# A change to a kernel

A Trainium2 kernel in raw Bass. Each change is traced through the code before it is run; then its result is given, and at the end why.

## The inputs

From the reference program:

~~~python
D_MODEL = 1024
BATCH = 1
SEQ = 256
DEPTH = 2
MEM_LEN = 256
POOL_WIDTH = D_MODEL // 2
POOL_GROUPS = 4
POOL_WINDOWS = (2, 4, 8, 16)
POOL_GROUP_IN = POOL_WIDTH // POOL_GROUPS
POOL_GROUP_OUT = D_MODEL // POOL_GROUPS
CONV_WIDTH = D_MODEL // 2
CONV_KERNEL = 31
IN_COLS = POOL_WIDTH + 2 * CONV_WIDTH + 2 * D_MODEL
N_XHEADS = 4
XHEAD_DIM = D_MODEL // N_XHEADS
D_FF = 2816
N_EXPERTS = 8
TOP_K = 2
N_DENSE = (DEPTH + 1) // 2
N_MOE = DEPTH // 2
EPS = 1e-6
kernel_name = "hybrid_pool_conformer_xattn_moe_trunk"
_drawn_inputs = setup_inputs
def setup_inputs(seed: int = 0) -> dict:
    key = jax.random.key(seed)
    ks = iter(jax.random.split(key, 32))
    f32 = jnp.float32
    def w(shape, fan_in):
        return jax.random.normal(next(ks), shape, f32) * (fan_in ** -0.5)
    def gain(shape):
        return 1.0 + 0.01 * jax.random.normal(next(ks), shape, f32)
    def bias(shape):
        return 0.01 * jax.random.normal(next(ks), shape, f32)
    return {
        "x": jax.random.normal(next(ks), (BATCH, SEQ, D_MODEL), f32),
        "mem": jax.random.normal(next(ks), (BATCH, MEM_LEN, D_MODEL), f32),
        "g_mix": gain((DEPTH, D_MODEL)),
        "w_in": w((DEPTH, D_MODEL, IN_COLS), D_MODEL),
        "w_pool": w((DEPTH, POOL_GROUPS, POOL_GROUP_IN, POOL_GROUP_OUT), POOL_GROUP_IN),
        "pool_scale": 1.0 + 0.02 * jax.random.normal(next(ks), (DEPTH, D_MODEL), f32),
        "w_dw": w((DEPTH, CONV_KERNEL, 1, CONV_WIDTH), CONV_KERNEL),
        "b_dw": bias((DEPTH, CONV_WIDTH)),
        "conv_ln_g": gain((DEPTH, CONV_WIDTH)),
        "conv_ln_b": bias((DEPTH, CONV_WIDTH)),
        "w_conv_out": w((DEPTH, CONV_WIDTH, D_MODEL), CONV_WIDTH),
        "w_mix_out": w((DEPTH, D_MODEL, D_MODEL), D_MODEL),
        "g_xattn": gain((DEPTH, D_MODEL)),
        "g_mem": gain((DEPTH, D_MODEL)),
        "w_xq": w((DEPTH, D_MODEL, D_MODEL), D_MODEL),
        "w_xkv": w((DEPTH, D_MODEL, 2 * D_MODEL), D_MODEL),
        "w_xo": w((DEPTH, D_MODEL, D_MODEL), D_MODEL),
        "g_ffn": gain((DEPTH, D_MODEL)),
        "w_ffn_gu": w((N_DENSE, D_MODEL, 2 * D_FF), D_MODEL),
        "w_ffn_down": w((N_DENSE, D_FF, D_MODEL), D_FF),
        "w_router": w((N_MOE, D_MODEL, N_EXPERTS), D_MODEL),
        "b_router": bias((N_MOE, N_EXPERTS)),
        "w_moe_gu": w((N_MOE, N_EXPERTS, D_MODEL, 2 * D_FF), D_MODEL),
        "w_moe_down": w((N_MOE, N_EXPERTS, D_FF, D_MODEL), D_FF),
        "g_final": gain((D_MODEL,)),
    }
def setup_inputs(seed=0):
    import zlib
    import numpy as np
    out = dict(_drawn_inputs(seed))
    spreads = {}
    factors = {'g_mix': 3.067,
     'conv_ln_g': 6.317,
     'conv_ln_b': 4.026,
     'g_xattn': 8.0,
     'g_mem': 8.0,
     'g_final': 185.002,
     'g_ffn': 8.0,
     'b_router': 64.0}
    for name, (base, spread) in spreads.items():
        noise = np.random.default_rng([zlib.crc32(name.encode()), seed]).standard_normal(out[name].shape)
        drawn = base * np.exp(spread * noise) if base else spread * noise
        out[name] = jnp.asarray(drawn.astype(out[name].dtype))
    for name, factor in factors.items():
        out[name] = (out[name] * factor).astype(out[name].dtype)
    return out
~~~

## The kernel

This version passes the check below. Parts that the changes do not touch are left out, as marked.

~~~python
import math
from contextlib import ExitStack
import concourse.bass as bass
from concourse import mybir
F32 = mybir.dt.float32
F32R = mybir.dt.float32r
I32 = mybir.dt.int32
ALU = mybir.AluOpType
ACT = mybir.ActivationFunctionType
X_AXIS = mybir.AxisListType.X
P = 128
EPS = 1e-6
UNIT = 2048
# ... lines 14 to 19 stand in the diff
        self.of = {}
        self.before = {}
        self.last = [None] * 8
    def add(self, label, bank):
        self.used[bank] += 1
        assert label not in self.of, label
        self.of[label] = (bank, self.used[bank])
        self.before[label], self.last[bank] = self.last[bank], label
def stream_plan(depth, n_blocks):
    units = []
    for L in range(depth):
# ... lines 31 to 63 left out
def trunk(nc, x, mem, g_mix, w_in, w_pool, pool_scale, w_dw, b_dw, conv_ln_g, conv_ln_b, w_conv_out,
          w_mix_out, g_xattn, g_mem, w_xq, w_xkv, w_xo, g_ffn, w_ffn_gu, w_ffn_down, w_router,
          b_router, w_moe_gu, w_moe_down, g_final, out):
    DEPTH, D = g_mix.shape
    S = x.shape[1]
    KC = D // P
    NT = S // P
    CW = w_dw.shape[3]
    CC = CW // P
    TAPS = w_dw.shape[1]
# ... lines 74 to 81 left out
    NE = w_moe_gu.shape[1]
    VROWS = 4 * DEPTH * KC + DEPTH * KC + 3 * DEPTH * CC
    assert (D, S, CW, DEPTH, NE) == (1024, 256, 512, 2, 8) and NB * FB == FF and VROWS <= P
    units = stream_plan(DEPTH, NB)
    NA = len(units)
    index = {u: n for n, u in enumerate(units)}
    MW = [1024, 1024, 512, 256]
    MB = len(MW)
# ... lines 90 to 98 left out
    plan = BankPlan()
    plan.add(("vec",), 0)
    def norm_id(kind, L):
        return {"mix": (0, 4), "mem": (1, 1), "xattn": (2, 5), "ffn": (3, 6), "final": (7, 7)}[kind][L]
    def plan_norm(kind, L, at=(4, 5, 6, 7), pieces=range(4)):
# ... lines 104 to 109 stand in the diff
            plan.add((kind, L, j), 2 * j + (kind == "b"))
# ... lines 111 to 122 left out
        elif kind in ("mix", "xo") and j % 2 == 0:
# ... lines 124 to 137 left out
        if (kind, j) == ("v", 1):
# ... lines 139 to 148 stand in the diff
        if (kind, j) == ("v", 3):
# ... lines 150 to 153 left out
        if kind == "gu" and j % 2 == 1:
            plan.add(("hT", L, j // 2), 2)
            if j == 1:
                for t in range(NT):
                    for n in range(2):
# ... lines 159 to 169 stand in the diff
    per = BankPlan()
# ... lines 171 to 192 left out
    with ExitStack() as ctx:
        def sb(name, shape, dt=F32):
            return ctx.enter_context(nc.sbuf_tensor(name, shape, dt))
        def sem(name):
            return ctx.enter_context(nc.semaphore(name))
        bank = [ctx.enter_context(nc.psum_tensor(f"bank{b}", [P, 512], F32)) for b in range(8)]
        bank_full = [sem(f"bank_full{b}") for b in range(8)]
# ... lines 200 to 229 left out
        WH = sb("WH", [P, HL, UNIT], F32R)
        WL = sb("WL", [P, HL, UNIT], F32R)
        xs = sb("xs", [P, NT, D])
        xn = sb("xn", [P, NT, D])
        def share(*users):
            made = []
            for tensors in users:
                with ExitStack() as scope:
                    made += [scope.enter_context(nc.sbuf_tensor(n, s, d)) for n, s, d in tensors]
            names, size = "_".join(t[0] for t in users[0]), max(
# ... lines 240 to 248 stand in the diff
            [("yh", [P, 2, D // 2], F32R), ("yl", [P, 2, D // 2], F32R)])
        hTh, hTl, fin_gain = share([("hTh", [P, 2, S], F32R), ("hTl", [P, 2, S], F32R)],
                                   [("fin_gain", [P, KC, P], F32)])
        XH = sb("XH", [P, KC, S], F32R)
# ... lines 253 to 266 stand in the diff
        PT = XH[:, 0:NT, P:2 * P]
        ident = sb("ident", [P, P])
        upper = sb("upper", [P, P])
        ones = sb("ones", [P, P])
        iota = sb("iota", [P, P])
        vec = sb("vec", [P, VROWS + DEPTH * TAPS * CC])
# ... lines 273 to 275 left out
        mhalf = sb("mhalf", [P, NT])
# ... lines 277 to 291 stand in the diff
        ebase = sb("ebase", [P, NE])
# ... lines 293 to 300 left out
        cnts = sb("cnts", [P, 4])
        n_it = sb("n_it", [1, 1], I32)
        smx = sb("smx", [P, 3, 8])
        GC = {"mix": 0, "xattn": DEPTH * KC, "mem": 2 * DEPTH * KC, "ffn": 3 * DEPTH * KC}
# ... lines 305 to 308 left out
        def gcol(kind, L, c):
            return vec[:, GC[kind] + L * KC + c:GC[kind] + L * KC + c + 1]
# ... lines 311 to 318 left out
        mem_in_s, rows_in, router_in, grow_in, gfin_in = (sem(n) for n in (
            "mem_landed", "rows_in", "router_in", "grow_in", "gfin_in"))
        c_id0, c_id, c_one, c_iota, c_cnt0, c_cnt, c_pad, vec_ready = (sem(n) for n in (
            "const_zeroed", "const_ident", "const_ones", "const_iota", "count_iota", "count_ready",
            "pads_zero", "vec_ready"))
        c_half = sem("const_minus_half")
        sq_done, var_ready, rstd_ready, xn_ready, ht_hi, ht_lo = (sem(n) for n in (
            "sq_done", "var_ready", "rstd_ready", "xn_ready", "ht_hi", "ht_lo"))
# ... lines 327 to 333 left out
        zc_ready, z_ready, z_hi, z_lo, x_add, kT_ready, v_ready, qT_ready = (sem(n) for n in (
            "zc_ready", "z_ready", "z_hi", "z_lo", "x_add", "kT_ready", "v_ready", "qT_ready"))
# ... lines 336 to 354 stand in the diff
            b, k = plan.of[label]
            return bank_full[b], k
# ... lines 357 to 364 left out
        def bk(label):
            return bank[plan.of[label][0]]
        def mbk(label):
            return bank[per.of[label][0]]
# ... lines 369 to 410 left out
        XN = {("mix", 0): 0, ("mem", 0): 1, ("mix", 1): 2, ("ffn", 1): 3}
        def xadd(L, stage, i):
            return 12 * L + {"mix": 0, "xo": 4, "ffn": 8}[stage] + i + 1
        def read(label):
            kind, *r = label
            if kind == "vec":
                return vec_ready, 1
# ... lines 418 to 427 stand in the diff
            if kind in ("mix", "xo", "ffn"):
                return x_add, xadd(L, kind, 2 * r[1] + r[2] if kind != "ffn" else 2 * r[2] + r[1])
            return {
                "a": lambda j: (cu_ready, 2 * L + j + 1),
                "b": lambda j: (sig_b, 2 * L + j + 1),
                "pin": lambda j: (pu_ready, 2 * L + j + 1),
                "gate": lambda j: (gate_ready, 8 * L + j + 1),
                "wpool": lambda b: (zp_ready, 8 * L + 2 * b + 2),
                "k": lambda j: (kT_ready, 4 * L + j + 1),
                "mean": lambda: (cen_ready, L + 1),
                "var": lambda: (cvar, L + 1),
                "cout": lambda b: (zc_ready, 4 * L + b + 1),
                "v": lambda m, t: (v_ready, 4 * L + 2 * m + t + 1),
                "q": lambda j: (qT_ready, 4 * L + j + 1),
                "score": lambda b: (p_exp, 8 * L + 2 * b + 2),
                "pT": lambda h: (pT_ready, 4 * L + h + 1),
                "pv": lambda h: (o_lo, 4 * L + h + 1),
                "gu": lambda b, t: (h_ready, 2 * b + t + 1),
                "hT": lambda b: (hT_lo, b + 1),
            }[kind](*r[1:])
# ... lines 448 to 489 left out
        def gathered(b):
            return bank[GATHER_BANK[b]][:, :].rearrange("p (c s) -> p c s", c=2)[:, :, 0:P]
# ... lines 492 to 584 left out
        for n, (kind, L, j) in enumerate(units):
# ... lines 586 to 589 left out
        for i, (kind, b, q) in enumerate(moe):
# ... lines 591 to 593 left out
        def _(pool):
# ... lines 595 to 610 left out
            for c, w in enumerate(WINDOWS):
                g.tensor_scalar(m16[:, c, :], m16[:, c, :], float(w), None, ALU.min).then_inc(c_cnt0, 1)
            g.iota(ebase[:, :], pattern=[[P, NE]], base=-1, channel_multiplier=0,
# ... lines 614 to 619 stand in the diff
                g.tensor_tensor(rs[:, N, :], vv[:, N, :], mhalf[:, :], ALU.pow).then_inc(rstd_ready, 1)
# ... lines 621 to 672 left out
            def link(ins):
# ... lines 674 to 680 stand in the diff
            link(g.tensor_tensor(COM, COM, slot1, ALU.add))
# ... lines 682 to 721 left out
        def _(act):
# ... lines 723 to 750 left out
            def x_squares(kind, L, stage, m):
                squares(norm_id(kind, L), xs, BY_HALF[2 * m:2 * m + 2],
                        lambda i, t: (x_add, xadd(L, stage, 2 * m + i)))
# ... lines 754 to 769 left out
            for n, (kind, L, j) in enumerate(units):
# ... lines 771 to 831 left out
                if kind == "cout":
                    for b in (2 * j, 2 * j + 1):
# ... lines 834 to 836 left out
                        a.activation(XH[:, 2 * b:2 * b + 2, :], gates[:, 8 + 2 * b:10 + 2 * b, :],
                                     ACT.Copy).then_inc(z_hi, 1)
# ... lines 839 to 849 stand in the diff
                    a.activation(qT[:, 2 * j:2 * j + 2, :],
                                 bk(("q", L, j))[:, :].rearrange("p (c s) -> p c s", c=2),
                                 ACT.Copy).then_inc(qT_ready, 1)
                if (kind, j) == ("q", 3):
                    act.wait_ge(rq_ready, L + 1)
                    for b in range(4):
                        act.wait_ge(nmx_ready, 4 * L + b + 1)
                        for h in range(2):
                            i = 2 * b + h
                            a.activation(prob[:, i, :], bk(("score", L, b))[:, h * S:h * S + S], ACT.Exp,
                                         bias=smx[:, 1, i:i + 1], scale=rq[:, b // 2:b // 2 + 1],
# ... lines 861 to 868 stand in the diff
                        act.wait_ge(*full(("pT", L, h)))
                        a.activation(pT[:, 2 * h:2 * h + 2, :],
                                     bk(("pT", L, h))[:, :].rearrange("p (c s) -> p c s", c=2),
                                     ACT.Copy).then_inc(pT_ready, 1)
                    for h in range(NH):
                        act.wait_ge(*full(("pv", L, h)))
                        a.activation(XH[:, 2 * h:2 * h + 2, :],
# ... lines 876 to 893 stand in the diff
                        act.wait_ge(*full(("gu", L, j // 2, t)))
# ... lines 895 to 902 left out
                if kind == "down" and j < NB - 1:
                    act.wait_ge(*full(("hT", L, j + 1)))
                    a.activation(hTh[:, :, :], bk(("hT", L, j + 1))[:, :].rearrange("p (c s) -> p c s", c=2),
                                 ACT.Copy).then_inc(hT_hi, 1)
                if kind == "down" and j == NB - 1:
                    squares(norm_id("mix", 1), xs, BY_TILE,
                            lambda i, t: (x_add, xadd(0, "ffn", 2 * t + i % 2)))
# ... lines 910 to 916 stand in the diff
            act.wait_ge(nit_ready, 1)
# ... lines 918 to 984 left out
        def _(dve):
# ... lines 986 to 988 left out
            def lo(n):
                dve.wait_ge(hi_ready, n + 1)
                s = raw[n % RING_A] if n < NA else raw[(n - NA) % RING_M]
                w = width(n)
                v.tensor_tensor(WL[:, n % HL, 0:w], s[:, 0:w], WH[:, n % HL, 0:w].bitcast(F32),
                                ALU.subtract).then_inc(lo_ready, 1)
            def norm_var(N):
                dve.wait_ge(sq_done, 4 * N + 4)
                v.scalar_tensor_tensor(vv[:, N, :], ss[:, N, :, 0], EPS, ss[:, N, :, 1], ALU.add,
                                       ALU.add).then_inc(var_ready, 1)
# ... lines 999 to 1049 left out
            for n, (kind, L, j) in enumerate(units):
# ... lines 1051 to 1157 left out
                if (kind, j) == ("v", 3):
                    for h in range(NH):
                        dve.wait_ge(o_hi, 4 * L + h + 1)
                        v.tensor_tensor(XL[:, 2 * h:2 * h + 2, :],
                                        bk(("pv", L, h))[:, :].rearrange("p (c s) -> p c s", c=2),
# ... lines 1163 to 1190 stand in the diff
                        dve.wait_ge(silu_done, 2 * b + t + 1)
# ... lines 1192 to 1214 left out
            def link(ins):
# ... lines 1216 to 1262 stand in the diff
            link(v.tensor_reduce(cnts[:, 0:1], bk(("count",))[:, 0:NE], X_AXIS, ALU.max))
# ... lines 1264 to 1281 stand in the diff
                def lo_m(i):
# ... lines 1283 to 1371 left out
        def _(pe):
            te = nc.tensor
            def claim(label):
                if plan.before[label]:
                    pe.wait_ge(*read(plan.before[label]))
                return bank[plan.of[label][0]]
            def done(ins, label):
                ins.then_inc(bank_full[plan.of[label][0]], 1)
            def mm3(out, ah, al, bh, bl, start, stop, shared=False):
                te.matmul(out, ah, bh, start=start, stop=False, skip_group_check=shared)
                te.matmul(out, ah, bl, start=False, stop=False, skip_group_check=shared)
                return te.matmul(out, al, bh, start=False, stop=stop, skip_group_check=shared)
# ... lines 1384 to 1399 left out
            def x_T(kind, L, stage, m):
                N, pieces = norm_id(kind, L), (2 * m, 2 * m + 1)
                ps = {b: claim(("norm", N, b)) for b in pieces}
                for t in range(NT):
                    pe.wait_ge(x_add, xadd(L, stage, 2 * m + t))
                    for b in pieces:
                        for c in range(2):
                            k = 2 * b + c
                            ins = te.transpose(ps[b][:, c * S + t * P:c * S + t * P + P],
                                               xs[:, t, k * P:k * P + P], ident[:, :])
                        if t == NT - 1:
                            done(ins, ("norm", N, b))
# ... lines 1412 to 1470 left out
            for n, (kind, L, j) in enumerate(units):
# ... lines 1472 to 1515 left out
                elif kind == "q":
# ... lines 1517 to 1525 left out
                    elif j > 1:
                        for c in range(2):
# ... lines 1528 to 1534 stand in the diff
                    wh, wl = split(n)
# ... lines 1536 to 1593 left out
                if (kind, j) == ("v", 3):
# ... lines 1595 to 1604 left out
                    for h in range(NH):
                        pe.wait_ge(pT_ready, 4 * L + h + 1)
                        ps = claim(("pv", L, h))
                        for dd in range(2):
                            for mc in range(2):
                                ins = te.matmul(ps[:, dd * S:dd * S + S],
# ... lines 1611 to 1634 stand in the diff
            done(te.matmul(ps[:, NE:2 * NE], upper[:, :], SEL[:, 1, :], start=False, stop=True), ("rank",))
# ... lines 1636 to 1660 stand in the diff
                back = prev is None
                prev = prev or per.last[per.of[label][0]]
                if not (back and prev[0] == "rowsT"):
                    pe.wait_ge(*mread(prev, back, turn))
# ... lines 1665 to 1671 stand in the diff
                        ps = claim_m(("hT", b, h), turn)
# ... lines 1673 to 1676 left out
                def rows_m(b):
                    pe.wait_ge(xg_in, upto(turn, 16, 16))
                    ps = claim_m(("rowsT", b), turn)
                    for c in range(4):
                        ins = te.transpose(ps[:, c * P:c * P + P], xg[:, (4 * b + c) * P:(4 * b + c) * P + P],
# ... lines 1682 to 1690 stand in the diff
                    pe.wait_ge(lo_ready, upto(turn, NM, NA + i + 1))
# ... lines 1692 to 1707 left out
                    elif kind == "gu":
                        fw, ks = MW[b], KC * 128 // MW[b]
                        if q == 0:
                            claim_m(("g", b, 0), turn)
                            if fw == 512:
# ... lines 1713 to 1726 stand in the diff
                            ins.then_inc(unit_used, 1)
# ... lines 1728 to 1741 stand in the diff
                            ins.then_inc(unit_used, 1)
                    if kind in ("g", "gu") and q == 0 and b:
                        hT_m(b - 1)
                    if (kind, b, q) == ("down", MB - 2, 0):
# ... lines 1746 to 1752 left out
                        else:
# ... lines 1754 to 1760 stand in the diff
            pe.wait_ge(PT_ready, 1)
# ... lines 1762 to 1787 left out
~~~

## The check

Each version is built for the chip and then run in the instruction-level simulator with its race detector on. The run must end, and the outputs must be finite and agree with the reference within bounds. A version can fail by a data race, a semaphore race, a deadlock, NaN or inf, wrong values, a read of memory that it has not written, or a refusal by the build. The simulator fills memory that was never written with NaN and refuses most reads of bytes that still belong to an earlier tile.

## Change 1, to the kernel above

~~~diff
--- before.py
+++ after.py
@@ -14,6 +14,7 @@
 RING_A = 4
 RING_M = 11
 HL = 3
+WARM = 6
 class BankPlan:
     def __init__(self):
         self.used = [0] * 8
@@ -104,6 +105,7 @@
         for b in pieces:
             plan.add(("norm", norm_id(kind, L), b), at[b])
     V_BANK, COUT_BANK, MIX_BANK = (6, 0), 2, (6, 4)
+    XT_BANK = (4, 5, 6, 7, 0)
     plan_norm("mix", 0)
     for (kind, L, j) in units:
         if kind in ("a", "b"):
@@ -139,10 +141,16 @@
             plan.add(("var", L), 5)
         if (kind, j) in (("mix", 2), ("q", 0)):
             plan_norm("xattn", L, (6, 7, 4, 5), (0, 1) if kind == "mix" else (2, 3))
-        if (kind, j) == ("xo", 2):
+        if (kind, L, j) == ("xo", 0, 2):
             plan_norm("ffn", L, pieces=(0, 1))
-        if (kind, L, j) in (("xo", 1, 3), ("gu", 0, 0)):
+        if (kind, L, j) == ("gu", 0, 0):
             plan_norm("ffn", L, pieces=(2, 3))
+        if (kind, L, j) == ("xo", 1, 2):
+            for i in range(2):
+                plan.add(("xT", i), XT_BANK[i])
+        if (kind, L, j) == ("xo", 1, 3):
+            for i in range(2, 5):
+                plan.add(("xT", i), XT_BANK[i])
         if (kind, j) == ("q", 3):
             for b in range(4):
                 plan.add(("score", L, b), 4 + b)
@@ -159,11 +167,10 @@
                         plan.add(("ffn", L, n, t), 4 + 2 * n + t)
         if kind == "down" and j == NB - 1:
             plan_norm("mix", 1)
-    plan.add(("logitsT",), 0)
-    plan.add(("logits",), 5)
+    plan.add(("logits",), 1)
     plan.add(("rank",), 2)
     plan.add(("count",), 3)
-    GATHER_BANK = (0, 1, 5, 6)
+    GATHER_BANK = (1, 6, 7, 4)
     for b in range(4):
         plan.add(("gather", b), GATHER_BANK[b])
     base = list(plan.used)
@@ -240,9 +247,10 @@
                 sum(math.prod(s[1:]) for n, s, d in tensors) for tensors in users)
             sb("home_" + names, [P, size])
             return made
-        MH, ML, hThm, hTlm, early0, early1 = share(
+        MH, ML, hThm, hTlm, early0, early1, xT = share(
             [("MH", [P, KC * S], F32R), ("ML", [P, KC * S], F32R)],
-            [("hThm", [P, D], F32R), ("hTlm", [P, D], F32R), ("early0", [P, D], F32), ("early1", [P, D], F32)])
+            [("hThm", [P, D], F32R), ("hTlm", [P, D], F32R), ("early0", [P, D], F32), ("early1", [P, D], F32)],
+            [("xT", [P, KC, S], F32)])
         SH, SL, ysb, sgm, yh, yl = share(
             [("SH", [P, CC, S], F32R), ("SL", [P, CC, S], F32R)],
             [("ysb", [P, D], F32), ("sgm", [P, D], F32)],
@@ -253,14 +261,11 @@
         XL = sb("XL", [P, KC, S], F32R)
         mTh = MH[:, :].rearrange("p (c s) -> p c s", s=S)
         mTl = ML[:, :].rearrange("p (c s) -> p c s", s=S)
-        xnh = MH[:, :].rearrange("p (t d) -> p t d", t=NT)
-        xnl = ML[:, :].rearrange("p (t d) -> p t d", t=NT)
         sh = sb("sh", [P, 4, FB])
         sg = sh[:, 0:2, :]
         hh = sh[:, 2:4, :]
         gain_rows = sh[:, :, :].rearrange("p a b -> p (a b)")
         PM = sb("PM", [P, NT, P])
-        PMr = hTh[:, 1, :].rearrange("p (t s) -> p t s", t=NT)
         hhm = sh[:, :, :].rearrange("p a b -> p (a b)")
         zeros = hTl[:, :, :].rearrange("p a b -> p (a b)").bitcast(F32)
         early = [early0[:, :], early1[:, :], xn[:, 0, :], xn[:, 1, :]]
@@ -277,15 +282,16 @@
         vv = sb("vv", [P, 8, NT])
         rs = sb("rs", [P, 8, NT])
         wr = sb("wr", [P, KC, NE])
-        wrh = sb("wrh", [P, KC, NE], F32R)
-        wrl = sb("wrl", [P, KC, NE], F32R)
+        wrg = sb("wrg", [P, KC, NE])
         brow = sb("brow", [1, NE])
         bias = sb("bias", [P, NE])
-        lgT = PM[0:NE, :, :].rearrange("p a b -> p (a b)")
         rq = sb("rq", [P, NT])
         unused = sb("unused", [P, 4])
-        lg = sb("lg", [P, 9, NT, NE])
-        LOG, F1, L2, F2, SEL, COM, TMP, PRI, SC = (lg[:, i] for i in range(9))
+        lg = sb("lg", [P, 10, NT, NE])
+        LOG, F1, L2, F2, SEL, COM, TMP, BEATEN, BEATS, RANK = (lg[:, i] for i in range(10))
+        beats = sb("beats", [P, NT, NE, NE])
+        tri = sb("tri", [P, NE, NE])
+        top = sb("top", [P, NE])
         m12 = sb("m12", [P, 8, NT])
         slotT = sb("slotT", [P, NT, 2 * NE + 1])
         cur = sb("cur", [P, 2, NT])
@@ -336,19 +342,20 @@
         mx_ready, nmx_ready, p_exp, rden, p_norm, pT_ready, o_hi, o_lo = (sem(n) for n in (
             "mx_ready", "nmx_ready", "p_exp", "rden", "p_norm", "pT_ready", "o_hi", "o_lo"))
         silu_done, h_ready, hT_hi, hT_lo = (sem(n) for n in ("silu_done", "h_ready", "hT_hi", "hT_lo"))
-        tab_ready, xnh_ready, xnl_ready, wr_hi, wr_lo, route, ex_ready, sel_ready = (sem(n) for n in (
-            "table_ready", "xnh_ready", "xnl_ready", "wr_hi", "wr_lo", "route", "ex_ready", "sel_ready"))
-        zero_ready, rq_ready, lgT_ready = sem("zero_ready"), sem("rq_ready"), sem("lgT_ready")
+        tab_ready, wrg_ready, xT_early, xT_late, route, ex_ready, sel_ready = (sem(n) for n in (
+            "table_ready", "wrg_ready", "xT_early", "xT_late", "route", "ex_ready", "sel_ready"))
+        zero_ready, rq_ready, tri_ready, top_ready, x_gained = (sem(n) for n in (
+            "zero_ready", "rq_ready", "tri_ready", "top_ready", "x_gained"))
         zeros_set, xrows_zero, ebase_set, dispatch, xrows_out, xg_in, gate_pair = (sem(n) for n in (
             "zeros_set", "xrows_zeroed", "expert_bases", "dispatch", "rows_dispatched", "rows_loaded",
             "gate_pair"))
         y_out, y_stored, early_go, early_in, early_add = (sem(n) for n in (
             "y_evicted", "y_stored", "early_go", "early_in", "early_added"))
-        nit_ready, cur_ready, PM_ready, PMr_ready, PT_ready, g_hi, g_lo, y_hi, y_lo, out_ready, stored = (
-            sem(n) for n in ("nit_ready", "cur_ready", "PM_ready", "PMr_ready", "PT_ready", "gather_hi",
+        nit_ready, cur_ready, PM_ready, PM0_ready, PT_ready, g_hi, g_lo, y_hi, y_lo, out_ready, stored = (
+            sem(n) for n in ("nit_ready", "cur_ready", "PM_ready", "PM0_ready", "PT_ready", "gather_hi",
                              "gather_lo", "y_hi", "y_lo", "out_ready", "stored"))
         gained, out_scaled = sem("gained"), sem("out_scaled")
-        ROUTE_DIFF, ROUTE_RANK, ROUTE_COUNT = 10, 13, 16
+        ROUTE_DIFF, ROUTE_RANK, ROUTE_PICK, ROUTE_COUNT = 10, 11, 12, 15
         DISPATCH_STEPS = 20
         POOL_STEPS = 2 + 5 * CC
         def full(label):
@@ -418,10 +425,10 @@
             if kind == "norm":
                 N, b = r
                 return (ht_hi if N == norm_id("mem", 0) else ht_lo), 4 * N + b + 1
-            if kind == "logitsT":
-                return lgT_ready, 1
+            if kind == "xT":
+                return (xT_early, r[0] + 1) if r[0] < 2 else (xT_late, r[0] - 1)
             if kind in ("logits", "rank", "count", "gather"):
-                return {"logits": (sel_ready, 4),
+                return {"logits": (sel_ready, 2),
                         "rank": (route, ROUTE_RANK), "count": (route, ROUTE_COUNT),
                         "gather": (g_lo, r[0] + 1 if r else 0)}[kind]
             L = r[0]
@@ -614,6 +621,10 @@
                    allow_small_or_imprecise_dtypes=True).then_inc(ebase_set, 1)
             g.memset(zeros, 0.0).then_inc(zeros_set, 1)
             g.memset(mhalf[:, :], -0.5).then_inc(c_half, 1)
+            g.memset(tri[:, :, :], 1.0).then_inc(tri_ready, 1)
+            pool.wait_ge(tri_ready, 1)
+            g.affine_select(out=tri[:, :, :], in_=tri[:, :, :], compare_op=ALU.is_gt, fill=0.0, base=0,
+                            pattern=[[-1, NE], [1, NE]], channel_multiplier=0).then_inc(tri_ready, 1)
             pool.wait_ge(c_half, 1)
             def rstd(N):
                 pool.wait_ge(var_ready, N + 1)
@@ -674,7 +685,7 @@
                 dp[0] += 1
                 ins.then_inc(dispatch, 1)
                 pool.wait_ge(dispatch, dp[0])
-            pool.wait_ge(route, ROUTE_RANK)
+            pool.wait_ge(route, ROUTE_PICK)
             pool.wait_ge(ebase_set, 1)
             slot1 = slotT[:, :, 0:NE]
             link(g.tensor_scalar(COM, slot1, float(P) + 0.5, float(NE * P - P), ALU.is_gt, ALU.mult))
@@ -839,11 +850,19 @@
                 if (kind, j) in (("mix", 2), ("q", 0)):
                     norm_hi("xattn", L, (0, 1) if kind == "mix" else (2, 3))
                     x_squares("xattn", L, "mix", kind == "q")
-                if (kind, j) == ("xo", 2):
+                if (kind, L, j) == ("xo", 0, 2):
                     norm_hi("ffn", L, (0, 1))
                     x_squares("ffn", L, "xo", 0)
-                if (kind, L, j) in (("xo", 1, 3), ("gu", 0, 0)):
+                if (kind, L, j) == ("gu", 0, 0):
                     norm_hi("ffn", L, (2, 3))
+                    x_squares("ffn", L, "xo", 1)
+                if (kind, L, j) == ("xo", 1, 2):
+                    x_squares("ffn", L, "xo", 0)
+                    for i in range(2):
+                        act.wait_ge(*full(("xT", i)))
+                        a.activation(xT[:, 2 * i:2 * i + 2, :], bk(("xT", i))[:, :].rearrange("p (c s) -> p c s", c=2),
+                                     ACT.Copy).then_inc(xT_early, 1)
+                if (kind, L, j) == ("xo", 1, 3):
                     x_squares("ffn", L, "xo", 1)
                 if kind == "q":
                     act.wait_ge(*full(("q", L, j)))
@@ -861,8 +880,6 @@
                                          accum_out=smx[:, 2, i:i + 1]).then_inc(p_exp, 1)
                 if (kind, L, j) == ("xo", 1, 0):
                     act.dma_start(gain_rows, g_ffn[1:2, :].to_broadcast([P, D])).then_inc(grow_in, 16)
-                    act.wait_ge(router_in, 16)
-                    a.activation(wrh[:, :, :], wr[:, :, :], ACT.Copy).then_inc(wr_hi, 1)
                 if (kind, j) == ("v", 3):
                     v_copies(L, 1)
                     for h in range(NH):
@@ -876,18 +893,16 @@
                                      bk(("pv", L, h))[:, :].rearrange("p (c s) -> p c s", c=2),
                                      ACT.Copy).then_inc(o_hi, 1)
                 if (kind, L, j) == ("xo", 1, 3):
-                    act.wait_ge(*full(("logitsT",)))
-                    a.activation(lgT[:, :], bk(("logitsT",))[0:NE, 0:S], ACT.Copy).then_inc(lgT_ready, 1)
-                    def xn_hi(t):
-                        act.wait_ge(xn_ready, 2 * XN["ffn", 1] + t + 1)
-                        a.activation(xnh[:, t], xn[:, t], ACT.Copy).then_inc(xnh_ready, 1)
-                    xn_hi(0)
                     hi(NA + 1)
+                    N = norm_id("ffn", 1)
+                    act.wait_ge(rstd_ready, N + 1)
+                    act.wait_ge(x_gained, 4)
+                    for t in range(NT):
+                        a.activation(xn[:, t, :], xn[:, t, :], ACT.Copy, scale=rs[:, N, t:t + 1]).then_inc(xn_ready, 1)
                     act.wait_ge(route, ROUTE_DIFF)
                     a.activation(m12[:, 3, :], m12[:, 2, :], ACT.Exp).then_inc(ex_ready, 1)
                     act.wait_ge(zero_ready, 1)
                     a.activation(cnts[:, 3:4], cnts[:, 2:3], ACT.Silu).then_inc(tab_ready, 1)
-                    xn_hi(1)
                 if kind == "gu" and j % 2 == 1:
                     act.wait_ge(rstd_ready, norm_id("ffn", 0) + 1)
                     for t in range(NT):
@@ -910,7 +925,10 @@
             def gather_hi(banks, at_full):
                 for b in banks:
                     act.wait_ge(*at_full(b))
-                    a.activation(XH[:, 2 * b:2 * b + 2, 0:P], gathered(b), ACT.Copy).then_inc(g_hi, 1)
+                    for c in range(2):
+                        ins = a.activation(XH[:, 2 * b + c, 0:P], gathered(b)[:, c, :], ACT.Copy,
+                                           scale=gcol("ffn", 1, 2 * b + c))
+                    ins.then_inc(g_hi, 1)
             gather_hi(range(4), lambda b: full(("gather", b)))
             act.sem_inc(y_out, 2)
             act.sem_inc(y_stored, 16)
@@ -1163,28 +1181,37 @@
                                         XH[:, 2 * h:2 * h + 2, :].bitcast(F32), ALU.subtract).then_inc(o_lo, 1)
                 if kind == "xo" and j % 2:
                     add_x(L, "xo", "xo", (j // 2,))
-                if (kind, j) == ("xo", 2):
+                if (kind, L, j) == ("xo", 0, 2):
                     norm_lo("ffn", L, (0, 1))
-                if (kind, L, j) == ("xo", 1, 2):
-                    dve.wait_ge(wr_hi, 1)
-                    dve.wait_ge(c_iota, 1)
-                    for t in range(NT):
-                        v.tensor_scalar(PRI[:, t, :], iota[:, 0:NE], -1.0, float(NE + 1), ALU.mult,
-                                        ALU.add).then_inc(sel_ready, 1)
-                    v.memset(cnts[:, 2:3], 0.0).then_inc(zero_ready, 1)
-                    v.tensor_tensor(wrl[:, :, :], wr[:, :, :], wrh[:, :, :].bitcast(F32),
-                                    ALU.subtract).then_inc(wr_lo, 1)
-                if (kind, L, j) in (("xo", 1, 3), ("gu", 0, 0)):
+                if (kind, L, j) == ("gu", 0, 0):
                     norm_lo("ffn", L, (2, 3))
                     norm_var(norm_id("ffn", L))
+                def x_with_gain(m):
+                    for t in range(NT):
+                        dve.wait_ge(sq_done, 4 * norm_id("ffn", 1) + 2 * m + t + 1)
+                        ms = slice(m * 512, m * 512 + 512)
+                        v.tensor_tensor(xn[:, t, ms], xs[:, t, ms], gain_rows[:, ms], ALU.mult).then_inc(x_gained, 1)
+                if (kind, L, j) == ("xo", 1, 2):
+                    dve.wait_ge(c_iota, 1)
+                    v.tensor_scalar(top[:, :], iota[:, 0:NE], -6.0, None, ALU.add).then_inc(top_ready, 1)
+                    v.memset(cnts[:, 2:3], 0.0).then_inc(zero_ready, 1)
+                    dve.wait_ge(router_in, 16)
+                    v.tensor_tensor(wrg[:, :, :], wr[:, :, :],
+                                    vec[:, GC["ffn"] + KC:GC["ffn"] + 2 * KC].unsqueeze(2).to_broadcast([P, KC, NE]),
+                                    ALU.mult).then_inc(wrg_ready, 1)
+                    dve.wait_ge(grow_in, 16)
+                    x_with_gain(0)
                 if (kind, L, j) == ("xo", 1, 3):
-                    N = norm_id("ffn", 1)
-                    dve.wait_ge(rstd_ready, N + 1)
-                    dve.wait_ge(grow_in, 16)
-                    def xn_with_gain(t):
-                        v.scalar_tensor_tensor(xn[:, t, :], xs[:, t, :], rs[:, N, t:t + 1], gain_rows, ALU.mult,
-                                               ALU.mult).then_inc(xn_ready, 1)
-                    xn_with_gain(0)
+                    def xT_copy(i, t, c0, nc_):
+                        dve.wait_ge(*full(("xT", i)))
+                        v.tensor_copy(xT[:, c0:c0 + nc_, t * P:t * P + P],
+                                      bk(("xT", i))[:, 0:nc_ * P].rearrange("p (c s) -> p c s", c=nc_)
+                                      ).then_inc(xT_late, 1)
+                    xT_copy(2, 0, 4, 4)
+                    xT_copy(3, 1, 4, 2)
+                    norm_var(norm_id("ffn", L))
+                    xT_copy(4, 1, 6, 2)
+                    x_with_gain(1)
                 if kind == "gu" and j % 2 == 1:
                     b = j // 2
                     for t in range(NT):
@@ -1216,47 +1243,42 @@
                 rt[0] += 1
                 ins.then_inc(route, 1)
                 dve.wait_ge(route, rt[0])
-            def wide(c):
-                return m12[:, c, :].unsqueeze(2).to_broadcast([P, NT, NE])
+            dve.wait_ge(rstd_ready, norm_id("ffn", 1) + 1)
             dve.wait_ge(*full(("logits",)))
             for t in range(NT):
                 v.scalar_tensor_tensor(LOG[:, t, :], bk(("logits",))[:, t * NE:t * NE + NE],
                                        rs[:, norm_id("ffn", 1), t:t + 1], bias[:, :], ALU.mult,
                                        ALU.add).then_inc(sel_ready, 1)
-            dve.wait_ge(sel_ready, 4)
-            def priorities(src, m):
-                for t in range(NT):
-                    v.scalar_tensor_tensor(SC[:, t, :], src[:, t, :], m12[:, m, t:t + 1], PRI[:, t, :],
-                                           ALU.is_equal, ALU.mult).then_inc(route, 1)
-                rt[0] += NT
+            dve.wait_ge(sel_ready, 2)
+            dve.wait_ge(tri_ready, 2)
+            dve.wait_ge(top_ready, 1)
+            link(v.tensor_tensor(beats[:, :, :, :], LOG.unsqueeze(3).to_broadcast([P, NT, NE, NE]),
+                                 LOG.unsqueeze(2).to_broadcast([P, NT, NE, NE]), ALU.is_ge))
+            link(v.tensor_tensor(beats[:, :, :, :], beats[:, :, :, :],
+                                 tri[:, :, :].unsqueeze(1).to_broadcast([P, NT, NE, NE]), ALU.mult))
+            v.tensor_reduce(BEATEN, beats[:, :, :, :].rearrange("p t a b -> p t b a"), X_AXIS, ALU.add
+                            ).then_inc(route, 1)
+            rt[0] += 1
+            link(v.tensor_reduce(BEATS, beats[:, :, :, :], X_AXIS, ALU.add))
+            link(v.tensor_tensor(RANK, BEATEN, BEATS, ALU.subtract))
+            ranks = top[:, :].unsqueeze(1).to_broadcast([P, NT, NE])
+            v.tensor_tensor(SEL, RANK, ranks, ALU.is_lt).then_inc(sel_ready, 1)
+            link(v.scalar_tensor_tensor(F1, RANK, 2.0, ranks, ALU.add, ALU.is_equal))
             link(v.tensor_reduce(m12[:, 0, :], LOG, X_AXIS, ALU.max))
-            priorities(LOG, 0)
-            dve.wait_ge(route, rt[0])
-            link(v.tensor_reduce(m12[:, 4, :], SC, X_AXIS, ALU.max))
-            link(v.tensor_tensor(F1, SC, wide(4), ALU.is_equal))
             link(v.scalar_tensor_tensor(L2, F1, -3.0e38, LOG, ALU.mult, ALU.add))
             link(v.tensor_reduce(m12[:, 1, :], L2, X_AXIS, ALU.max))
-            priorities(L2, 1)
-            v.tensor_tensor(m12[:, 2, :], m12[:, 1, :], m12[:, 0, :], ALU.subtract).then_inc(route, 1)
-            dve.wait_ge(route, rt[0])
-            rt[0] += 1
+            link(v.tensor_tensor(m12[:, 2, :], m12[:, 1, :], m12[:, 0, :], ALU.subtract))
             assert rt[0] == ROUTE_DIFF
-            link(v.tensor_reduce(m12[:, 5, :], SC, X_AXIS, ALU.max))
-            link(v.tensor_tensor(F2, SC, wide(5), ALU.is_equal))
-            v.tensor_tensor(SEL, F1, F2, ALU.add).then_inc(sel_ready, 1)
-            xn_with_gain(1)
             dve.wait_ge(*full(("rank",)))
             link(v.scalar_tensor_tensor(slotT[:, :, 0:NE],
                                         bk(("rank",))[:, 0:NT * NE].rearrange("p (t e) -> p t e", t=NT), 1.0,
                                         SEL, ALU.add, ALU.mult))
             assert rt[0] == ROUTE_RANK
             for t in range(NT):
-                ins = v.tensor_scalar(PMr[:, t, :], iota[:, :], slotT[:, t, 0:1], None, ALU.is_equal)
-            ins.then_inc(PMr_ready, 1)
-            for t in range(NT):
-                dve.wait_ge(xnh_ready, t + 1)
-                v.tensor_tensor(xnl[:, t], xn[:, t], xnh[:, t].bitcast(F32),
-                                ALU.subtract).then_inc(xnl_ready, 1)
+                v.tensor_scalar(PM[:, t, :], iota[:, :], slotT[:, t, 0:1], rs[:, norm_id("ffn", 1), t:t + 1],
+                                ALU.is_equal, ALU.mult).then_inc(PM0_ready, 1)
+            link(v.scalar_tensor_tensor(F2, RANK, 1.0, ranks, ALU.add, ALU.is_equal))
+            assert rt[0] == ROUTE_PICK
             link(v.tensor_scalar(slotT[:, :, NE:2 * NE], slotT[:, :, 0:NE], -float(P), None, ALU.add))
             link(v.memset(slotT[:, :, 2 * NE:2 * NE + 1], 0.0))
             dve.wait_ge(*full(("count",)))
@@ -1264,18 +1286,22 @@
             assert rt[0] == ROUTE_COUNT
             link(v.tensor_scalar(cnts[:, 1:2], cnts[:, 0:1], float(P), float(NE), ALU.is_gt, ALU.mult))
             v.tensor_scalar(n_it[:, 0:1], cnts[0:1, 1:2], float(NE - 1), None, ALU.add).then_inc(nit_ready, 1)
-            lo(NA + 1)
             def gather_lo(banks, want):
                 for b in banks:
                     dve.wait_ge(g_hi, want(b))
-                    v.tensor_tensor(XL[:, 2 * b:2 * b + 2, 0:P], gathered(b),
-                                    XH[:, 2 * b:2 * b + 2, 0:P].bitcast(F32), ALU.subtract).then_inc(g_lo, 1)
-            gather_lo(range(4), lambda b: b + 1)
+                    for c in range(2):
+                        kk = 2 * b + c
+                        ins = v.scalar_tensor_tensor(XL[:, kk, 0:P], gathered(b)[:, c, :], gcol("ffn", 1, kk),
+                                                     XH[:, kk, 0:P].bitcast(F32), ALU.mult, ALU.subtract)
+                    ins.then_inc(g_lo, 1)
             dve.wait_ge(ex_ready, 1)
             link(v.tensor_scalar(m12[:, 6, :], m12[:, 3, :], 1.0, None, ALU.add))
             v.reciprocal(m12[:, 6, :], m12[:, 6, :]).then_inc(gate_pair, 1)
             dve.wait_ge(gate_pair, 1)
             v.tensor_tensor(m12[:, 7, :], m12[:, 3, :], m12[:, 6, :], ALU.mult).then_inc(gate_pair, 1)
+            gather_lo((0, 1), lambda b: b + 1)
+            lo(NA + 1)
+            gather_lo((2, 3), lambda b: b + 1)
             dve.wait_ge(nit_ready, 1)
             n = dve.value_load(n_it[0:1, 0:1], min_val=NE - 1, max_val=2 * NE - 1)
             def turn_vector(turn, last):
@@ -1528,7 +1554,17 @@
                             q_part(L, j, c, range(KC))
                 elif kind == "xo":
                     token_major(n, kind, L, j, XH, XL, j < 2 and (lambda k: (o_lo, 4 * L + k // 2 + 1)))
-                    if j == 2:
+                    if (L, j) == (1, 2):
+                        for i in range(2):
+                            ps = claim(("xT", i))
+                            for t in range(NT):
+                                pe.wait_ge(x_add, xadd(1, "xo", t))
+                                for c in range(2):
+                                    kk = 2 * i + c
+                                    ins = te.transpose(ps[:, c * S + t * P:c * S + t * P + P],
+                                                       xs[:, t, kk * P:kk * P + P], ident[:, :])
+                            done(ins, ("xT", i))
+                    if (L, j) == (0, 2):
                         x_T("ffn", L, "xo", 0)
                 elif kind == "gu":
                     b = j // 2
@@ -1611,24 +1647,37 @@
                                                 v_sb[:, mc, h * HD + dd * P:h * HD + dd * P + P],
                                                 pT[:, 2 * h + mc, :], start=(mc == 0), stop=(mc == 1))
                         done(ins, ("pv", L, h))
-            N = norm_id("ffn", 1)
-            ps = claim(("logitsT",))
-            def logits_T(chunks):
-                for k in chunks:
-                    pe.wait_ge(ht_lo, 4 * N + k // 2 + 1)
-                    ins = mm3(ps[0:NE, 0:S], wrh[:, k, :], wrl[:, k, :], XH[:, k, :], XL[:, k, :], k == 0,
-                              k == KC - 1)
+            def late_xT(i, t, chunks):
+                ps = claim(("xT", i))
+                for c, kk in enumerate(chunks):
+                    ins = te.transpose(ps[:, c * P:c * P + P], xs[:, t, kk * P:kk * P + P], ident[:, :])
+                done(ins, ("xT", i))
+            def logits(t, chunks):
+                for kk in chunks:
+                    ins = te.matmul(bk(("logits",))[:, t * NE:t * NE + NE], xT[:, kk, t * P:t * P + P], wrg[:, kk, :],
+                                    start=(t, kk) == (0, 0), stop=(t, kk) == (1, KC - 1), skip_group_check=True)
                 return ins
-            pe.wait_ge(wr_lo, 1)
-            logits_T(range(4))
-            x_T("ffn", 1, "xo", 1)
-            done(logits_T(range(4, KC)), ("logitsT",))
-            ps = claim(("logits",))
-            pe.wait_ge(lgT_ready, 1)
-            for t in range(NT):
-                ins = te.transpose(ps[:, t * NE:t * NE + NE], lgT[:, t * P:t * P + P], ident[0:NE, 0:NE])
-            done(ins, ("logits",))
-            pe.wait_ge(sel_ready, 5)
+            pe.wait_ge(x_add, xadd(1, "xo", 2))
+            late_xT(2, 0, range(4, KC))
+            pe.wait_ge(wrg_ready, 1)
+            pe.wait_ge(xT_early, 2)
+            claim(("logits",))
+            logits(0, (0, 1))
+            pe.wait_ge(x_add, xadd(1, "xo", 3))
+            late_xT(3, 1, (4, 5))
+            late_xT(4, 1, (6, 7))
+            logits(0, (2, 3))
+            logits(1, range(4))
+            pe.wait_ge(xT_late, 1)
+            logits(0, range(4, KC))
+            pe.wait_ge(xT_late, 2)
+            logits(1, (4, 5))
+            pe.wait_ge(xT_late, 3)
+            done(logits(1, (6, 7)), ("logits",))
+            for i in range(WARM):
+                te.matmul(bank[4][:, :], XH[:, 0, 0:P], XH[:, 0:2, :].rearrange("p c s -> p (c s)"), start=True,
+                          stop=True)
+            pe.wait_ge(sel_ready, 3)
             ps = claim(("rank",))
             te.matmul(ps[:, 0:NE], upper[:, :], SEL[:, 0, :], start=True, stop=True)
             te.matmul(ps[:, NE:2 * NE], ones[:, :], SEL[:, 0, :], start=True, stop=False)
@@ -1636,25 +1685,18 @@
             ps = claim(("count",))
             te.matmul(ps[:, 0:NE], ones[:, :], SEL[:, 0, :], start=True, stop=False)
             done(te.matmul(ps[:, 0:NE], ones[:, :], SEL[:, 1, :], start=False, stop=True), ("count",))
-            def gather(b, first=False):
-                for c in range(2):
-                    k = 2 * b + c
-                    o = bank[GATHER_BANK[b]][:, c * 2 * P:c * 2 * P + 2 * P].rearrange("p (a s) -> p a s", a=2)
-                    for i, (src, t) in enumerate(((xnh, 0), (xnh, 1), (xnl, 0), (xnl, 1))):
-                        if first and b == 0 and c == 0 and i >= 2:
-                            pe.wait_ge(xnl_ready, t + 1)
-                        ins = te.matmul(o, src[:, t, k * P:k * P + P],
-                                        PMr[:, t, :].unsqueeze(1).to_broadcast([P, 2, P]), start=(i == 0),
-                                        stop=(i == 3))
-                ins.then_inc(bank_full[GATHER_BANK[b]], 1)
-            pe.wait_ge(xnh_ready, NT)
-            pe.wait_ge(PMr_ready, 1)
-            for b in range(4):
-                claim(("gather", b))
-                gather(b, True)
+            def gather(b):
+                ps = claim(("gather", b))
+                for t in range(NT):
+                    pe.wait_ge(PM0_ready, t + 1)
+                    for c in range(2):
+                        kk = 2 * b + c
+                        ins = te.matmul(ps[:, c * 2 * P:c * 2 * P + P], xs[:, t, kk * P:kk * P + P], PM[:, t, :],
+                                        start=(t, c) == (0, 0), stop=(t, c) == (NT - 1, 1), skip_group_check=True)
+                done(ins, ("gather", b))
+            for b in range(3):
+                gather(b)
             pe.wait_ge(nit_ready, 1)
-            for b in (2, 3, 4, 7):
-                pe.wait_ge(*read(plan.last[b]))
             n = pe.value_load(n_it[0:1, 0:1], min_val=NE - 1, max_val=2 * NE - 1)
             def claim_m(label, turn):
                 prev = per.before[label]
@@ -1665,7 +1707,7 @@
                 return mbk(label)
             def done_m(ins, label):
                 ins.then_inc(bank_full[per.of[label][0]], 1)
-            def turn_tensor(turn, last):
+            def turn_tensor(turn, last, first=False):
                 def hT_m(b):
                     for h in range(max(1, MW[b] // 512)):
                         pe.wait_ge(h_ready, upto(turn, MP, 2 * NB + piece[b, h] + 1))
@@ -1682,9 +1724,16 @@
                                            ident[:, :])
                     done_m(ins, ("rowsT", b))
                 for i, (kind, b, q) in enumerate(moe):
-                    if i == 0:
+                    if first and i == 1:
+                        gather(3)
+                    if first and i < 4:
+                        pe.wait_ge(g_lo, i + 1)
+                    if first and i == 4:
+                        for bb in (0, 5, 2, 3):
+                            pe.wait_ge(*read(plan.last[bb]))
+                    if not first and i == 0:
                         pe.wait_ge(g_lo, upto(turn, 2, 3))
-                    if i == 2:
+                    if not first and i == 2:
                         pe.wait_ge(g_lo, upto(turn, 2, 4))
                     if kind == "down" and q % 2 == 0:
                         pe.wait_ge(hT_lo, upto(turn, MP, NB + piece[b, q // 2] + 1))
@@ -1713,14 +1762,14 @@
                                 claim_m(("u", b, 0), turn)
                         for k in range(ks):
                             kk = ks * q + k
-                            xh, xl, first, final = XH[:, kk, 0:P], XL[:, kk, 0:P], kk == 0, kk == KC - 1
+                            xh, xl, opens, final = XH[:, kk, 0:P], XL[:, kk, 0:P], kk == 0, kk == KC - 1
                             o = k * 2 * fw
-                            ins = mm3(mbk(("g", b, 0))[:, :], xh, xl, wh[:, o:o + 512], wl[:, o:o + 512], first, final)
+                            ins = mm3(mbk(("g", b, 0))[:, :], xh, xl, wh[:, o:o + 512], wl[:, o:o + 512], opens, final)
                             if final:
                                 done_m(ins, ("g", b, 0))
                             if fw == 512:
                                 ins = mm3(mbk(("u", b, 0))[:, :], xh, xl, wh[:, o + 512:o + 1024],
-                                          wl[:, o + 512:o + 1024], first, final)
+                                          wl[:, o + 512:o + 1024], opens, final)
                                 if final:
                                     done_m(ins, ("u", b, 0))
                         if q < fw // 128 - 1:
@@ -1728,14 +1777,14 @@
                     else:
                         wh = wh.rearrange("p (k n) -> p k n", k=2)
                         wl = wl.rearrange("p (k n) -> p k n", k=2)
-                        first, final = (b, q) == (0, 0), b == MB - 1
+                        opens, final = (b, q) == (0, 0), b == MB - 1
                         for m in range(2):
-                            ps = claim_m(("y", m), turn) if first else bank[3 + m]
+                            ps = claim_m(("y", m), turn) if opens else bank[3 + m]
                             ms = slice(m * 512, m * 512 + 512)
                             for k in range(2):
                                 ks = slice((2 * q + k) * P, (2 * q + k) * P + P)
                                 ins = mm3(ps[:, :], hThm[:, ks], hTlm[:, ks], wh[:, k, ms], wl[:, k, ms],
-                                          first and k == 0, final and k == 1)
+                                          opens and k == 0, final and k == 1)
                             if final:
                                 done_m(ins, ("y", m))
                         if not final:
@@ -1754,7 +1803,8 @@
                             rows_m(0)
                     if (kind, b, q) == ("down", MB - 2, 1) and not last:
                         rows_m(1)
-            with pe.Fori(0, n) as it:
+            turn_tensor(0, False, True)
+            with pe.Fori(1, n) as it:
                 turn_tensor(it, False)
             turn_tensor(n, True)
             turn = n
~~~

### Trace

1. The hunks in order.
- `WARM = 6`.
- Plan: `XT_BANK` (4,5,6,7,0). Labels `xT` replace layer 1's ffn norm pieces. `logits` moves to bank 1, and `GATHER_BANK` becomes (1,6,7,4).
- `share` gains `xT` over MH/ML. `xnh`, `xnl`, `PMr`, `lgT`, `wrh`, `wrl`, `PRI` and `SC` go. `wrg`, `beats`, `tri` and `top` come.
- Semaphores `wrg_ready`, `xT_early`, `xT_late`, `tri_ready`, `top_ready`, `x_gained` and `PM0_ready`, with new ROUTE constants.
- `read`: `xT` and `logits` counts. Pool: `tri`, and a wait for `ROUTE_PICK`.
- ACT: squares, `xT` copies, `xn` scaling, gather copies with a gain.
- DVE: `wrg`, gain products, `xT` copies, rank by comparisons, `PM` for the gather, `gather_lo` split around `lo(NA + 1)`.
- PE: early and late transposes, direct fp32 logits, warm matmuls, new gather, turn 0 unrolled, `first` renamed `opens`.

2. Early transposes. PE at xo(1,2) waits `xadd(1,"xo",t)` for t=0,1, and chunks kk=0..3 are columns 0..511, exactly the half that those adds finish. ACT copies two chunks of 256 each and raises `xT_early` to 1, 2. `read` gives r+1. Banks 4 and 5 were used by the removed ffn norm pieces at the same place, so `claim` meets the same predecessors there.

3. Late transposes. `late_xT(2,0,4..7)` follows x_add 2 of layer 1, and `late_xT(3,..)` and `(4,..)` follow x_add 3. The DVE copies in order 2, 3, 4, giving `xT_late` 1, 2, 3, and `read` gives r-1 = 1, 2, 3. PE's waits 1, 2, 3 precede t0 chunks 4..7, t1 chunks 4,5 and t1 chunks 6,7. All 16 (chunk, tile) blocks are written before use.

4. Does `xT` overwrite live MH bytes? `xT` is 2048 words, the size of MH, and later hThm+hTlm. Its writers wait for PE transposes issued after the v matmuls. TensorE's matmuls complete in program order by the Trainium skill's TensorE page, so earlier PE reads of MH are over. hThm is next written after a PE transpose of turn 0, which follows the logits. early0/early1 lie in the second 2048 words, outside `xT`.

5. Logits accumulation. Only (t,kk)=(0,0) has start. Tile 1's first matmul has start=False into columns 8..15, whose bits that start cleared over the whole bank. By the Trainium skill's PSUM page it overwrites, then adds. The single group shares one start. `sel_ready` 1, 2 come from the LOG ops, SEL makes 3, and PE waits 3.

6. Is the algebra of the direct logits right? Sum of x·gain·w, then times `rs`, plus bias. The DVE now waits `rstd_ready` before reading `rs`, replacing the wait that left with `xn_with_gain`. `wrg` takes vec columns `GC["ffn"]+KC` to `+2*KC`, layer 1's chunks.

7. Ranking. `tri[a,b]`=1 for b>a. BEATS[e] counts later b with LOG e ≥ LOG b, and BEATEN[e] earlier a that beat or tie e. True rank = BEATEN + (7-e) - BEATS = RANK+7-e. `iota` must begin at 1, since it is matched with slots of value rank+1, so top = e-5. SEL: RANK<e-5 is rank<2. F1: RANK+2==e-5 is rank 0. F2: RANK+1==e-5 is rank 1. Correct, ties included. The operands have three free dims (2,8,8), which fits the three-dimensional patterns of a tensor_tensor.

8. Route counts: 1 compare, 2 mask, 3 BEATEN, 4 BEATS, 5 RANK, 6 F1, 7 max, 8 L2, 9 max, 10 diff = ROUTE_DIFF. Slots 11, F2 12 = PICK, 13, 14, count 15. The asserts hold. RANK waits route 4, so BEATEN has landed. Pool waits 12 and so sees both F1 and F2. SEL is read by the slot op after `full(("rank",))`, which depends on SEL through PE.

9. `xn`. Could the gain product collide with squares output? `x_with_gain(m)` waits `sq_done` 4N+2m+t+1, the square of that half and tile. ACT scales in place after `x_gained` 4 and `rstd_ready`, then increments `xn_ready` twice, as the DVE did. At xo(1,2) ACT issues the squares before its `xT` wait, so the DVE waiting on them meets no cycle in the printed lines. `hi(NA + 1)` now precedes the scaling; it needs its raw slot's load and PE's earlier units.

10. Warm matmuls write bank 4, whose reader ended by `pe.wait_ge(xT_early, 2)`. They read XH chunks 0,1, still the attention output. `gather_hi` writes XH after `full(("gather", b))`, issued later on PE. Bank 4 is then written only by PE's gather(3), which starts afresh.

11. Gather. `PM` = (iota==slot)·rs, two fp32 pointer scalars. Output columns c·256..+127 agree with `gathered`. Start at (0,0) clears the bank, c=1 overwrites, t=1 adds. ACT and DVE both apply `gcol`, giving XH and x·g-XH. Is the gain applied twice to later turns? `rowsT` packs four 128-column chunks per bank, which `gathered` does not fit, so those use other code.

12. Gather 3 comes at i=1 of turn 0 and reads `PM` and `xs`. DVE's `gather_lo((2, 3))` waits `g_hi` 4, hence gather 3, before `turn_vector`, so a DVE rewrite of PM is ordered. PE needs lo(NA+1) at i=1, and the DVE issues it after `gather_lo((0, 1))`, needing only gathers 0 and 1. No cycle. Units i=0..3 use chunks 2i, 2i+1 and wait `g_lo` i+1.

13. Banks before i=4. The wait on (2,3,4,7) is gone. Banks 0 and 5 were released by `xT_late` 3 and `xT_early` 2; 2 and 3 by `nit_ready`, behind both route counts. Bank 1 is free after `g_lo` 1. Only an up-projection or gate tile in 4, 6 or 7 at i=0 would collide; that plan (lines 171 to 192) is left out.

14. Name clash: `first` is now a parameter, and both printed assignments became `opens`. The g/u branch (1692 to 1707) is left out. `turn_tensor(0, False, True)` then `Fori(1, n)` runs the same turns. Space: beats 512 B, tri 256, top 32, lg 64, less 256 for wrh/wrl becoming wrg; under 1 KiB, and PM, `xT` add none.

15. Weighing: no printed line shows a fault. The riskiest access is gather(3) into bank 4 from `PM` and `xs` inside turn 0, closed on the reader side by the `g_hi` wait in `gather_lo((2, 3))` and on PE by `pe.wait_ge(g_lo, i + 1)`. What remains is the unseen bank plan of the first gate tiles. The forecast is a pass.

Verdict before the run: it passes the check (chance of passing: 77 in 100).

### Result

The version passed the check. It also gave the right result on a Trainium2 chip.

## Why change 1 passed

A near version failed with a data race:

~~~text
RaceCondition: Single-core race (core 0)
READ(rs) without proper synchronization with prior op WRITE(rs) which is Pool instruction #82, but this READ is only synchronized with Pool instructions through #81.
Prior Instruction I-986 :  PL TensorTensor wait:S[var_ready]>=7 out=[dt.float32@rs_set+12:[[16, 128], [1, 2]]] in=[dt.float32@vv_set+12:[[16, 128], [1, 2]], dt.float32@mhalf_set:[[2, 128], [1, 2]]] op=AluOpType.pow  update:S[rstd_ready]++1
[cut]
~~~

From that version to this one:

~~~diff
--- before.py
+++ after.py
@@ -1244,4 +1244,5 @@
                 ins.then_inc(route, 1)
                 dve.wait_ge(route, rt[0])
+            dve.wait_ge(rstd_ready, norm_id("ffn", 1) + 1)
             dve.wait_ge(*full(("logits",)))
             for t in range(NT):
~~~

The weak spot is the DVE's wait for `rs`. The LOG ops apply `rs` after the matmuls in both kernels, and PE's logits do not use it: it now multiplies unnormalized `xT` by `wrg`. So `dve.wait_ge(*full(("logits",)))` proves nothing about `rs`. Pool computes it with `ALU.pow` after DVE's `norm_var`, while DVE goes on to `xT_copy(4, 1, 6, 2)`, `x_with_gain(1)` and the LOG ops.

In the kernel before the change, DVE had `dve.wait_ge(rstd_ready, N + 1)` ahead of `xn_with_gain(0)`. The change removes that wait, and `dve.wait_ge(rstd_ready, norm_id("ffn", 1) + 1)` before the LOG ops takes its place. `norm_id("ffn", 1)` is 6, so it waits for 7. It also covers the later `PM` ops, which read the same `rs`.

The near version lacks only this line. Its message names the Pool write at `rs_set+12`, which is row 6 times 2 columns, with `var_ready` at 7. The reader is cut off; likely it is the first `scalar_tensor_tensor` into LOG. The rule comes from the message: a read must be synchronized with the write by another engine. The Trainium skill likewise says that engines are ordered only through semaphores.

The trace in hindsight. The forecast was right. Step 6 decided it: it names the new `rstd_ready` wait and the one it replaces, though the last step ranks `gather(3)` as riskier. One statement is false. Step 10 says bank 4 is "then written only by PE's gather(3)"; the printed `bank[3 + m]` is bank 4 for m=1, so the `y` tile writes it later. Step 11 on later turns ("so those use other code") and step 13 on the gate tiles' banks rest on left-out lines. The pass settles both doubts for the simulator run, and the correct chip result shows no harm there. The route counts 10, 11, 12 and 15, the `xT` counts and the rank algebra recount correctly.

To carry over. When a per-row scale is applied after a matmul that does not use it, the matmul's completion does not imply that the scale is ready. When code that held a wait is removed, check that every later reader on that engine is still ordered after the scale's own writer, by its own wait or through another engine that waited for it.
